# A change to a kernel

A Trainium2 kernel in Tile. Each change is traced through the code before it is run; then its result is given, and at the end why.

## The inputs

From the reference program:

~~~python
D_MODEL = 2048
BATCH = 1
SEQ = 256
DEPTH = 1
DEC_BATCH = 8
DEC_SEQ = 8
PAST_LEN = 2048
PAGE_SIZE = 128
POOL_WIDTH = D_MODEL
POOL_WINDOWS = (2, 4, 8, 16)
POOL_GROUPS = len(POOL_WINDOWS)
POOL_GROUP_DIM = POOL_WIDTH // POOL_GROUPS
POOL_BUF = max(POOL_WINDOWS) - 1
SSM_INNER = 2 * D_MODEL
SSM_HEAD_DIM = 64
SSM_HEADS = SSM_INNER // SSM_HEAD_DIM
SSM_STATE = 128
SSM_GROUPS = 8
SSM_CONV = 4
SSM_CHUNK = 128
SSM_CONV_DIM = SSM_INNER + 2 * SSM_GROUPS * SSM_STATE
MEM_LEN = 256
MEM_HEADS = 4
MEM_HEAD_DIM = D_MODEL // MEM_HEADS
FFN_DIM = 256 * ((8 * D_MODEL // 3 + 255) // 256)
FFN_CONV = 3
IN_WIDTHS = (POOL_WIDTH, SSM_INNER, SSM_CONV_DIM, SSM_HEADS, D_MODEL, D_MODEL)
IN_SPLITS = tuple(int(s) for s in np.cumsum(IN_WIDTHS)[:-1])
N_IN = sum(IN_WIDTHS)
EPS = 1e-6
kernel_name = "pool_ssd_gated_hybrid_decode_step"
~~~

The reference program's inputs, by name, type and shape:

~~~text
x_prompt: float32 [1, 256, 2048]
x_sample: float32 [8, 8, 2048]
state_pool: float32 [1, 8, 15, 2048]
state_ssm_conv: float32 [1, 8, 3, 6144]
state_ssm: float32 [1, 8, 64, 64, 128]
state_ffn_conv: float32 [1, 8, 2, 11264]
cache_mem_k: float32 [1, 8, 256, 4, 512]
cache_mem_v: float32 [1, 8, 256, 4, 512]
mem_prompt: float32 [1, 256, 2048]
norm_mix: float32 [1, 2048]
w_in: float32 [1, 2048, 16448]
w_pool_group: float32 [1, 4, 512, 512]
pool_scale: float32 [1, 2048]
w_pool_out: float32 [1, 2048, 2048]
ssm_conv_w: float32 [1, 4, 6144]
ssm_conv_b: float32 [1, 6144]
ssm_dt_bias: float32 [1, 64]
ssm_a_log: float32 [1, 64]
ssm_d: float32 [1, 64]
ssm_norm: float32 [1, 4096]
w_ssm_out: float32 [1, 4096, 2048]
w_out: float32 [1, 2048, 2048]
norm_mem_q: float32 [1, 2048]
w_mem_q: float32 [1, 2048, 2048]
w_mem_o: float32 [1, 2048, 2048]
norm_mem_kv: float32 [1, 2048]
w_mem_k: float32 [1, 2048, 2048]
w_mem_v: float32 [1, 2048, 2048]
norm_ffn: float32 [1, 2048]
w_ffn_up: float32 [1, 2048, 11264]
ffn_conv_w: float32 [1, 3, 11264]
ffn_conv_b: float32 [1, 11264]
w_ffn_down: float32 [1, 5632, 2048]
norm_final: float32 [2048]
~~~

## The kernel

This version passes the check below. Parts that the changes do not touch are left out, as marked.

~~~python
import math
from contextlib import ExitStack
import numpy as np
import concourse.bacc as bacc
import concourse.bass as bass
import concourse.tile as tile
from concourse import mybir
from concourse.bass_utils import run_bass_kernel_spmd
F32 = mybir.dt.float32
F32R = mybir.dt.float32r
AF = mybir.ActivationFunctionType
ALU = mybir.AluOpType
AX = mybir.AxisListType
PSUM = bass.MemoryType.PSUM
DRAM = bass.MemoryType.DRAM
D = 2048
KC = D // 128
SEQ = 256
NB = 8
NS = 8
T = SEQ + NB * NS
MEM = 256
INNER = 4096
GROUPS = 8
HEADS = 64
CONV_DIM = 6144
FFN = 5632
FC = FFN // 128
MH = 4
HD = 512
EPS = 1e-6
AHEAD = 300
SLABS = [(0, 12), (12, 12), (24, 12), (36, 8)]
V_MKV, V_MIX, V_MQ, V_FFN, V_FIN, V_PS = 0, 16, 32, 48, 64, 80
V_CW = 96
V_CB = V_CW + 4 * 48
V_SN = V_CB + 48
V_D = V_SN + 32
V_FW = V_D + 32
V_FB = V_FW + 3 * 88
V_N = V_FB + 88
C_ID, C_CM, C_SM, C_BM, C_PC = 0, 128, 256, 320, 324
C_N = C_PC + 64
def bcast(ap, shape):
    return ap.broadcast_to(list(shape))
class Kernel:
    def __init__(self, ctx, tc, I, O):
        self.ctx, self.tc, self.nc, self.I, self.O = ctx, tc, tc.nc, I, O
    def pool(self, name, bufs=1, space=None, ctx=None):
        kw = {} if space is None else {"space": space}
        return (ctx or self.ctx).enter_context(
            self.tc.tile_pool(name=name, bufs=bufs, **kw))
    def unit(self, src):
        nc = self.nc
        with self.tc.high_priority(offset=self.ahead):
            raw = self.wraw.tile([128, 1024], F32, tag="raw", name="raw")
            nc.sync.dma_start(out=raw, in_=src)
            wh = self.wsp.tile([128, 1024], F32R, tag="wh", name="wh")
            wl = self.wsp.tile([128, 1024], F32R, tag="wl", name="wl")
            nc.scalar.copy(out=wh, in_=raw)
            nc.vector.tensor_tensor(out=wl, in0=raw, in1=wh.bitcast(F32), op=ALU.subtract)
        return wh, wl
    def mm3(self, out, wh, wl, xh, xl, first, last):
        nc = self.nc
        nc.tensor.matmul(out, lhsT=wh, rhs=xh, start=first, stop=False)
        nc.tensor.matmul(out, lhsT=wh, rhs=xl, start=False, stop=False)
        nc.tensor.matmul(out, lhsT=wl, rhs=xh, start=False, stop=last)
    def acc(self, n=T):
        return self.psa.tile([128, 512], F32, tag="acc", name="acc")[:, :n]
    def misc(self):
        return self.psm.tile([128, 512], F32, tag="misc", name="misc")
    def dense(self, w, n, xh, xl, kc=KC, cols=128, t=T):
        out = self.acc(t)[:cols]
        per = 1024 // cols
        for u in range((kc + per - 1) // per):
            wh, wl = self.unit(w[n, u] if cols == 128 else w)
            for j in range(min(per, kc - u * per)):
                k = u * per + j
                s = slice(j * cols, (j + 1) * cols)
                self.mm3(out, wh[:, s], wl[:, s], xh[:, k, :], xl[:, k, :], k == 0, k == kc - 1)
        return out
    def dense2(self, w, n2, k4s, xh, xl, k0=0):
        a = [self.acc(), self.acc()]
        for ui, u in enumerate(k4s):
            wh, wl = self.unit(w[n2, u])
            for o in range(2):
                for j in range(4):
                    s = slice((o * 4 + j) * 128, (o * 4 + j + 1) * 128)
                    k = k0 + ui * 4 + j
                    self.mm3(a[o], wh[:, s], wl[:, s], xh[:, k, :], xl[:, k, :],
                             ui == 0 and j == 0, ui == len(k4s) - 1 and j == 3)
        return a
    def vec(self, col):
        return self.vecs[:, col:col + 1]
    def split(self, hi, lo, src):
        self.nc.scalar.copy(out=hi, in_=src)
        self.nc.vector.tensor_tensor(out=lo, in0=src, in1=hi.bitcast(F32), op=ALU.subtract)
    def split_gain(self, hi, lo, src, g):
        self.nc.scalar.activation(out=hi, in_=src, func=AF.Copy, scale=g)
        self.nc.vector.scalar_tensor_tensor(out=lo, in0=src, scalar=g, in1=hi.bitcast(F32),
                                            op0=ALU.mult, op1=ALU.subtract)
    def sum_square(self, c, src):
        if c == 0:
            self.parts = []
        if c < KC - 2:
            self.square_into(self.ssum, src, c == 0, T)
            return
        sq = self.small.tile([128, T], F32, tag="sq", name="sq", bufs=2)
        self.nc.scalar.activation(out=sq, in_=src, func=AF.Square)
        self.parts.append(sq)
    def square_into(self, ssum, src, first, n):
        nc = self.nc
        if first:
            nc.scalar.activation(out=ssum, in_=src, func=AF.Square)
            return
        sq = self.small.tile([128, T], F32, tag="sq", name="sq", bufs=2)[:, :n]
        nc.scalar.activation(out=sq, in_=src, func=AF.Square)
        nc.gpsimd.tensor_tensor(out=ssum, in0=ssum, in1=sq, op=ALU.add)
    def rstd(self, out, ssum, ones, n, more=()):
        nc = self.nc
        ps = self.misc()[:, :n]
        sums = [ssum, *more]
        for i, t in enumerate(sums):
            nc.tensor.matmul(ps, lhsT=ones, rhs=t, start=i == 0, stop=i == len(sums) - 1)
        nc.scalar.activation(out=out, in_=ps, func=AF.Ln, bias=self.eps)
        nc.scalar.activation(out=out, in_=out, func=AF.Exp, scale=-0.5)
        t = self.small.tile([128, T], F32, tag="sq", name="newton", bufs=2)[:, :n]
        nc.vector.tensor_tensor(out=t, in0=out, in1=out, op=ALU.mult)
        nc.vector.scalar_tensor_tensor(out=t, in0=ps, scalar=EPS, in1=t, op0=ALU.add, op1=ALU.mult)
        nc.vector.tensor_scalar(out=t, in0=t, scalar1=-0.5, scalar2=1.5, op0=ALU.mult, op1=ALU.add)
        nc.vector.tensor_tensor(out=out, in0=out, in1=t, op=ALU.mult)
    def setup(self):
        nc, I = self.nc, self.I
        self.ahead = 0
        self.wraw = self.pool("wraw", 4)
        self.wsp = self.pool("wsp", 3)
        self.const = self.pool("const")
        self.small = self.pool("small")
        self.dram = self.pool("dram", space=DRAM)
        self.psa = self.pool("psa", 4, PSUM)
        self.psm = self.pool("psm", 4, PSUM)
        self.a0 = self.pool("a0")
        self.xp = self.pool("xp")
        self.vecs = self.const.tile([128, V_N], F32, name="vecs")
        self.cst = self.const.tile([128, C_N], F32, name="cst")
        self.ones_d = self.const.tile([128, 128], F32, name="ones_d")
        self.ones_g = self.const.tile([128, 128], F32, name="ones_g")
        self.eps = self.const.tile([128, 1], F32, name="eps")
        nc.gpsimd.memset(self.ones_d, 1.0 / D)
        nc.gpsimd.memset(self.ones_g, 1.0 / 512)
        nc.gpsimd.memset(self.eps, EPS)
        self.ident = self.cst[:, C_ID:C_ID + 128]
    def transpose(self, out, src, n=128):
        self.nc.tensor.transpose(out, src, self.ident[:n, :n])
    def acts0(self):
        return [self.a0.tile([128, KC, T], F32R, tag=t, name=t) for t in ("a0h", "a0l")]
    def acts1(self):
        return [self.a1.tile([128, KC, T], F32R, tag=t, name=t) for t in ("a1h", "a1l")]
    def mem_and_norm(self, p):
        nc, I, O = self.nc, self.I, self.O
        self.k_dram = self.dram.tile([128, KC, MEM], F32, name="k_dram")
        self.v_dram = self.dram.tile([2, 128, D], F32, name="v_dram")
        self.xnh, self.xnl = self.acts0()
        m = p.tile([128, KC, MEM], F32, name="m")
        x = self.xp.tile([128, KC, T], F32, tag="x", name="x_in")
        self.gain_mkv = self.const.tile([128, KC], F32, name="gain_mkv")
        self.warm = self.const.tile([128, 1], F32, name="warm")
        nc.scalar.copy(out=self.warm, in_=self.eps)
        nc.sync.dma_start(out=self.gain_mkv, in_=I["vecs"][:, V_MKV:V_MKV + KC])
        nc.sync.dma_start(out=m[:, 0:2, :], in_=I["mem"][:, 0:2, :])
        mgh = p.tile([128, KC, MEM], F32R, name="mgh")
        mgl = p.tile([128, KC, MEM], F32R, name="mgl")
        ssm = p.tile([128, MEM], F32, name="ssm")
        sx = p.tile([128, T], F32, name="sx")
        rx = p.tile([128, T], F32, name="rx")
        rm = p.tile([128, MEM], F32, name="rm")
        rt = p.tile([128, 2], F32, name="rt")
        def values(cb, before=lambda u: None):
            a = [self.acc(512), self.acc(512)]
            for u in range(8):
                before(u)
                wh, wl = self.unit(I["w_mem_v"][cb, u])
                for j in range(2):
                    k = 2 * u + j
                    s = slice(j * 512, j * 512 + 512)
                    for mc in range(2):
                        ms = slice(mc * 128, mc * 128 + 128)
                        nc.tensor.matmul(a[mc], lhsT=mgh[:, k, ms], rhs=wh[:, s], start=k == 0, stop=False)
                        nc.tensor.matmul(a[mc], lhsT=mgh[:, k, ms], rhs=wl[:, s], start=False, stop=False)
                        nc.tensor.matmul(a[mc], lhsT=mgl[:, k, ms], rhs=wh[:, s], start=False, stop=k == KC - 1)
            return a
        def values_out(cb, a):
            for mc in range(2):
                v = p.tile([128, 512], F32, tag="v", name="v", bufs=2)
                nc.scalar.activation(out=v, in_=a[mc], func=AF.Copy, scale=rt[:, mc:mc + 1])
                c = slice(cb * 512, cb * 512 + 512)
                nc.scalar.dma_start(out=O["mem_v"][mc * 128:mc * 128 + 128, c], in_=v)
                nc.scalar.dma_start(out=self.v_dram[mc, :, c], in_=v)
        def norm_x():
            self.rstd(rx, sx, self.ones_d, T)
            for k in range(KC):
                xn = p.tile([128, T], F32, tag="xn", name="xn", bufs=2)
                nc.vector.scalar_tensor_tensor(out=xn, in0=x[:, k, :], scalar=self.vec(V_MIX + k), in1=rx,
                                               op0=ALU.mult, op1=ALU.mult)
                self.split(self.xnh[:, k, :], self.xnl[:, k, :], xn)
        kts = {}
        def keys(n):
            h, j = divmod(n, 4)
            if j == 0:
                kts[h] = p.tile([128, 4, MEM], F32, tag="kt", name="kt", bufs=2)
            a = self.dense(I["w_mem_k"], n, mgh, mgl, t=MEM)
            nc.vector.tensor_tensor(out=kts[h][:, j, :], in0=a, in1=rm, op=ALU.mult)
            if j == 3:
                nc.scalar.dma_start(out=O["mem_k"][:, 4 * h:4 * h + 4, :], in_=kts[h])
                nc.scalar.dma_start(out=self.k_dram[:, 4 * h:4 * h + 4, :], in_=kts[h])
        def split_mem(u):
            if u == 1:
                nc.sync.dma_start(out=m[:, 2:4, :], in_=I["mem"][:, 2:4, :])
            if u in (2, 4, 6):
                nc.sync.dma_start(out=m[:, 2 * u:2 * u + 4, :], in_=I["mem"][:, 2 * u:2 * u + 4, :])
            for k in (2 * u, 2 * u + 1):
                self.split_gain(mgh[:, k, :], mgl[:, k, :], m[:, k, :], self.gain_mkv[:, k:k + 1])
            for k in (2 * u, 2 * u + 1):
                self.square_into(ssm, m[:, k, :], k == 0, MEM)
        def square_x(u):
            if u == 0:
                nc.sync.dma_start(out=self.cst, in_=I["cst"])
                nc.sync.dma_start(out=self.vecs, in_=I["vecs"])
            if u % 2 == 0:
                nc.sync.dma_start(out=x[:, 2 * u:2 * u + 4, :], in_=I["x"][:, 2 * u:2 * u + 4, :])
            for k in (2 * u, 2 * u + 1):
                self.square_into(sx, x[:, k, :], k == 0, T)
        def by_token(u):
            square_x(u)
            if u == 1:
                self.rstd(rm, ssm, self.ones_d, MEM)
            if u == 6:
                for mc in range(2):
                    pt = self.misc()[:, :128]
                    self.transpose(pt, rm[:, mc * 128:mc * 128 + 128])
                    nc.vector.tensor_copy(out=rt[:, mc:mc + 1], in_=pt[:, 0:1])
                values_out(0, a0)
# ... lines 243 to 250 left out
    def time_steps(self, s, p):
        nc, I = self.nc, self.I
        self.la_dram = self.dram.tile([HEADS, T], F32, name="la_dram")
        self.el_dram = self.dram.tile([HEADS, T], F32, name="el_dram")
        self.dec_dram = self.dram.tile([HEADS, 10], F32, name="dec_dram")
        self.t_dt = s.tile([128, 3, HEADS], F32, name="t_dt")
        self.t_la = s.tile([128, 3, HEADS], F32, name="t_la")
        self.t_end = s.tile([128, 2, HEADS], F32, name="t_end")
        self.t_wq = s.tile([128, 2, HEADS], F32, name="t_wq")
        self.dec = s.tile([128, HEADS, 10], F32, name="dec")
        if True:
            def tl(n, w=T):
                return p.tile([HEADS, w], F32, name=n)
            hv = tl("hv", 2)
            self.tc.keep_in_program_order(nc.scalar.dma_start(out=hv, in_=I["head_vecs"]))
            na = tl("na", 1)
            nc.scalar.activation(out=na, in_=hv[:, 1:2], func=AF.Exp)
            a = self.dense(I["w_dt"], 0, self.xnh, self.xnl, cols=64)
            xd, u, den, s_, s2, q, dt, la, lb = (tl(n) for n in ("xd", "u", "den", "s_", "s2", "q", "dt", "la", "lb"))
            nc.scalar.activation(out=xd, in_=a, func=AF.Identity, bias=hv[:, 0:1])
            nc.vector.tensor_scalar_mul(u, xd, -1.0)
            nc.vector.tensor_tensor(out=u, in0=xd, in1=u, op=ALU.max)
            nc.scalar.activation(out=u, in_=u, func=AF.Exp, scale=-1.0)
            nc.vector.tensor_scalar_add(den, u, 2.0)
            nc.vector.reciprocal(out=den, in_=den)
# ... lines 276 to 284 left out
            def seg(t, j):
                if j == 0:
                    return t[:, :SEQ].rearrange("p (c t) -> p c t", c=2)
                return t[:, SEQ:].rearrange("p (c t) -> p c t", c=NB)
# ... lines 289 to 312 left out
            wq = p.tile([HEADS, 2, 4, 32], F32, name="wq")
# ... lines 314 to 331 left out
            def v3(a_, j):
                return a_.rearrange("p (j h) -> p j h", j=j)
# ... lines 334 to 339 left out
    def ssd_setup(self, s):
        nc = self.nc
        self.ext = [s.tile([128, 356], F32, name=f"ext{i}") for i in range(3)]
        for e in self.ext:
            nc.gpsimd.memset(e, 0.0)
        self.ei = 0
        self.xds = s.tile([128, 512], F32, name="xds")
        self.gs_ = s.tile([128, 8, 64], F32, name="gs_")
        nc.gpsimd.memset(self.xds[64:], 0.0)
        nc.gpsimd.memset(self.gs_[64:], 0.0)
    def xbc(self, s, g):
        nc, I, O = self.nc, self.I, self.O
        r = {}
        def job(i):
            if i == 0:
                r["prev"] = s.tile([128, 6, NB, 3], F32, tag="cprev", name="cprev", bufs=1)
                nc.sync.dma_start(out=r["prev"], in_=I["state_conv"][g])
                r["new"] = s.tile([128, 6, 9, 3], F32, tag="cnew", name="cnew", bufs=1)
                r["B"] = s.tile([128, T], F32, tag="B", name="B", bufs=2)
                r["C"] = s.tile([128, T + 24], F32, tag="C", name="C", bufs=2)
                r["x"] = s.tile([128, 4, T], F32, tag="x", name="x", bufs=2)
# ... lines 361 to 369 left out
            ca = s.tile([128, 348], F32, tag="ca", name="ca", bufs=2)
# ... lines 371 to 384 left out
    def ssd(self, s, g, r):
        nc, I, O = self.nc, self.I, self.O
# ... lines 387 to 389 left out
        def heads(ap):
            return ap.rearrange("p (h d) -> p h d", h=8)
        def by_token():
            Bt, Ct = r["B"], r["C"]
            el = v["el"] = s.tile([128, 4, 192], F32, tag="el", name="el")
# ... lines 395 to 398 left out
            for j in range(3):
                n = 128 if j < 2 else 64
                e = s.tile([128, 8, 128], F32, tag="g", name="g", bufs=2) if j < 2 else self.gs_
# ... lines 402 to 404 left out
            bt = v["bt"] = s.tile([128, 2, 128], F32, tag="bt", name="bt")
# ... lines 406 to 409 left out
            cbm = s.tile([128, T], F32, tag="cbm", name="cbm")
# ... lines 411 to 428 left out
        def x_by_token():
            xs = r["x"]
            for j in range(2):
                ps = self.misc()
                for c in range(4):
                    self.transpose(ps[:, c * 128:c * 128 + 128], xs[:, c, j * 128:j * 128 + 128])
                d = s.tile([128, 512], F32, tag="xd", name="xd", bufs=2)
                nc.vector.tensor_tensor(out=heads(d), in0=heads(ps), in1=bcast(self.t_dt[:, j, hs].unsqueeze(2), [128, 8, 64]), op=ALU.mult)
                w = s.tile([128, 512], F32, tag="xw", name="xw", bufs=2)
                nc.gpsimd.tensor_tensor(out=heads(w), in0=heads(d), in1=bcast(self.t_end[:, j, hs].unsqueeze(2), [128, 8, 64]), op=ALU.mult)
                v["xd"].append(d)
                v["xw"].append(w)
        def sample_by_token():
            xs = r["x"]
            ps = self.misc()
            for c in range(4):
                self.transpose(ps[:64, c * 128:c * 128 + 128], xs[:, c, SEQ:T])
            nc.vector.tensor_tensor(out=heads(self.xds[:64]), in0=heads(ps[:64]),
                                    in1=bcast(self.t_dt[:64, 2, hs].unsqueeze(2), [64, 8, 64]), op=ALU.mult)
            v["xd"].append(self.xds)
        def quad_copies(q):
            Bt, xs = r["B"], r["x"]
            ss = slice(SEQ + 32 * q, SEQ + 32 * q + 32)
            xq = v["xq"] = s.tile([128, 4, 4, 32], F32, tag="xq", name="xq")
            nc.gpsimd.tensor_copy(out=xq, in_=bcast(xs[:, :, ss].unsqueeze(2), [128, 4, 4, 32]))
            bq = v["bq"] = s.tile([128, 4, 32], F32, tag="bq", name="bq")
            nc.gpsimd.tensor_copy(out=bq, in_=bcast(Bt[:, ss].unsqueeze(1), [128, 4, 32]))
        def quads(q):
# ... lines 457 to 460 left out
            xf = s.tile([128, 512], F32, tag="ye", name="xf")
            nc.vector.tensor_tensor(out=heads(xf), in0=heads(ps), in1=bcast(self.t_wq[:, q, hs].unsqueeze(2), [128, 8, 64]), op=ALU.mult)
            xr = v["xr"] = s.tile([128, 512], F32R, tag="xr", name="xr")
# ... lines 464 to 468 left out
            br = v["br"] = s.tile([128, 128], F32R, tag="br", name="br")
            nc.scalar.copy(out=br, in_=ps[:, :128])
            nc.vector.tensor_tensor(out=br[64:], in0=ps[64:, :128], in1=br[64:].bitcast(F32), op=ALU.subtract)
        def states():
            bt, xw = v["bt"], v["xw"]
            s0 = v["s0"] = s.tile([128, 512], F32, tag="s0", name="s0")
            fin = s.tile([128, 512], F32, tag="fin", name="fin")
            ps = self.misc()
            nc.tensor.matmul(ps, lhsT=bt[:, 0], rhs=xw[0], start=True, stop=True)
            nc.scalar.copy(out=s0, in_=ps)
            ps = self.misc()
            nc.tensor.matmul(ps, lhsT=bt[:, 1], rhs=xw[1], start=True, stop=True)
            nc.gpsimd.tensor_tensor(out=heads(fin), in0=heads(s0), in1=bcast(self.dec[:, hs, 1:2], [128, 8, 64]), op=ALU.mult)
            nc.vector.tensor_tensor(out=fin, in0=fin, in1=ps, op=ALU.add)
            nc.scalar.dma_start(out=O["ssm_prompt"][g], in_=fin)
        def diagonal():
            xs, xd, gt = r["x"], v["xd"], v["gt"]
            y = v["y"] = s.tile([128, 4, T], F32, tag="y", name="y")
# ... lines 487 to 496 left out
        def off_prompt():
            s0, Ct, el = v["s0"], r["C"], v["el"]
            yo = v["yo"] = s.tile([128, 4, 192], F32, tag="yo", name="yo")
            ps = self.misc()
            for c in range(4):
                cs = slice(c * 128, c * 128 + 128)
                nc.tensor.matmul(ps[:, cs], lhsT=s0[:, cs], rhs=Ct[:, 128:256], start=True, stop=True)
            nc.vector.tensor_tensor(out=yo[:, :, :128], in0=ps.rearrange("p (c t) -> p c t", c=4), in1=el[:, :, :128], op=ALU.mult)
        def load_states(i):
            t = v["hin"][i] = s.tile([128, 2, 512], F32, tag="hin", name="hin", bufs=3)
            nc.sync.dma_start(out=t, in_=I["state_ssm"][g, i])
        def off_sample(q):
            Ct = r["C"]
            pq = self.misc()
            for j in range(4):
                b = 4 * q + j
                nc.tensor.matmul(pq[32 * j:32 * j + 32, :], lhsT=Ct[:, SEQ + 8 * b:SEQ + 8 * b + 32],
                                 rhs=v["hin"][b // 2][:, b % 2, :], start=True, stop=True)
            ye = v["ye"] = s.tile([128, 512], F32, tag="ye", name="ye")
            nc.scalar.copy(out=ye, in_=pq)
        def off_sample_out(q):
            ye, yo, el = v["ye"], v["yo"], v["el"]
            pt = self.misc()
            for c in range(4):
                self.transpose(pt[:, c * 128:c * 128 + 128], ye[:, c * 128:c * 128 + 128])
            qs = slice(128 + 32 * q, 160 + 32 * q)
            nc.vector.tensor_tensor(out=yo[:, :, qs].rearrange("p c (b t) -> p c b t", b=4),
                                    in0=pt.rearrange("p (c b t) -> p c b t", c=4, b=4)[:, :, :, :8],
                                    in1=el[:, :, qs].rearrange("p c (b t) -> p c b t", b=4), op=ALU.mult)
        def update(i):
# ... lines 527 to 530 left out
            for k in range(2):
                j = C_BM + (b + k) % 4
                sb = s.tile([128, 128], F32R, tag="sb", name="sb", bufs=2)
# ... lines 534 to 538 left out
        def add_off():
            nc.gpsimd.tensor_tensor(out=v["y"][:, :, 128:], in0=v["y"][:, :, 128:], in1=v["yo"], op=ALU.add)
# ... lines 541 to 555 left out
    def gate(self, s, g, v, c):
        nc = self.nc
        if c == 0:
            v["ssum"] = s.tile([128, T], F32, tag="ssum", name="ssum")
        y = v["y"]
        a = self.dense(self.I["w_z"], 4 * g + c, self.xnh, self.xnl)
        z = s.tile([128, T], F32, tag="z", name="z", bufs=1)
        nc.scalar.activation(out=z, in_=a, func=AF.Silu)
        nc.vector.tensor_tensor(out=y[:, c], in0=y[:, c], in1=z, op=ALU.mult)
        self.square_into(v["ssum"], y[:, c], c == 0, T)
    def group_norm(self, s, g, v):
        nc, y = self.nc, v["y"]
        r = s.tile([128, T], F32, tag="ry", name="ry")
        self.rstd(r, v["ssum"], self.ones_g, T)
        yh = s.tile([128, 4, T], F32R, tag="yh", name="yh")
        yl = s.tile([128, 4, T], F32R, tag="yl", name="yl")
        for c in range(4):
            nc.vector.scalar_tensor_tensor(out=y[:, c], in0=y[:, c], scalar=self.vec(V_SN + 4 * g + c), in1=r,
                                           op0=ALU.mult, op1=ALU.mult)
            self.split(yh[:, c], yl[:, c], y[:, c])
        v["yhl"] = (yh, yl)
    def ssm_out(self, g, v, n2):
        nc = self.nc
        for o, a in enumerate(self.dense2(self.I["w_ssm_out"], n2, [g], *v["yhl"])):
            dst = self.accs[:, 2 * n2 + o]
            if g == 0:
                nc.scalar.copy(out=dst, in_=a)
            else:
                nc.vector.tensor_tensor(out=dst, in0=dst, in1=a, op=ALU.add)
    def gate_pool(self, s, c):
        nc = self.nc
        a = self.dense(self.I["w_gp"], c, self.xnh, self.xnl)
        t = s.tile([128, T], F32, tag="z", name="gp", bufs=1)
        nc.scalar.activation(out=t, in_=a, func=AF.Sigmoid)
        nc.scalar.dma_start(out=self.gp_dram[:, c], in_=t)
    def mixer_ssd(self):
        self.gp_dram = self.dram.tile([128, KC, T], F32, name="gp_dram")
        with ExitStack() as st:
            tp = self.pool("tables", ctx=st)
            with ExitStack() as st2:
                p = self.pool("mem", ctx=st2)
                jobs = self.mem_and_norm(p)
                for j in jobs[:8]:
                    j()
                tables = self.time_steps(tp, p)
                for j in jobs[8:]:
                    j()
                tables()
            self.accs = self.xp.tile([128, KC, T], F32, tag="x", name="accs")
            s = self.pool("ssd", ctx=st)
            self.ssd_setup(s)
            r, jobs = self.xbc(s, 0)
            for j in jobs:
                j()
            prev = None
            for g in range(GROUPS):
                v, steps = self.ssd(s, g, r)
                if g + 1 < GROUPS:
                    r, jobs = self.xbc(s, g + 1)
                else:
                    jobs = [lambda c=c: self.gate_pool(s, c) for c in range(6)]
                if prev is not None:
                    jobs = jobs + [lambda n=n, g=g, p=prev: self.ssm_out(g - 1, p, n) for n in range(8)]
                jobs = jobs + [lambda c=c, g=g, v=v: self.gate(s, g, v, c) for c in range(4)]
                if prev is None:
                    steps = {i: [f for k in ks for f in steps.get(k, [])] for i, ks in
                             enumerate([(1,), (2,), (3,), (4,), (5,), (6, 7, 9, 10, 12), (13,), (15,)])}
                for i, j in enumerate(jobs):
                    j()
                    if i == 0 and prev is not None:
                        self.group_norm(s, g - 1, prev)
                    for f in steps.get(i, []):
                        f()
                prev = v
            self.gate_pool(s, 6)
            self.group_norm(s, GROUPS - 1, prev)
            self.gate_pool(s, 7)
            self.gate_pool(s, 8)
            for n in range(8):
                self.ssm_out(GROUPS - 1, prev, n)
    def mixer_pool(self):
        nc, I, O = self.nc, self.I, self.O
        ph, pl = self.acts1()
        with ExitStack() as st:
            s = self.pool("poolp", ctx=st)
            prev = s.tile([128, KC, NB, 15], F32, name="pprev")
            nc.sync.dma_start(out=prev, in_=I["state_pool"])
            new = s.tile([128, KC, 9, 15], F32, name="pnew")
            exts = [s.tile([128, 463], F32, name=f"pext{i}") for i in range(2)]
            for e in exts:
                nc.gpsimd.memset(e, 0.0)
            def window(k):
                dh = s.tile([128, 4, T], F32R, tag="dh", name="dh")
                dl = s.tile([128, 4, T], F32R, tag="dl", name="dl")
                w = 2 << k
                for i in range(4):
# ... lines 652 to 654 left out
                    es = e[:, 271:455].rearrange("p (b t) -> p b t", b=NB)
                    nc.gpsimd.tensor_copy(out=es[:, :, :15], in_=prev[:, c])
                    nc.scalar.copy(out=e[:, 15:271], in_=a[:, :SEQ])
                    nc.scalar.copy(out=es[:, :, 15:], in_=a[:, SEQ:].rearrange("p (b t) -> p b t", b=NB))
                    nc.gpsimd.tensor_copy(out=new[:, c], in_=e[:, 256:463].rearrange("p (b t) -> p b t", b=9)[:, :, :15])
                    cur, lo = e, 0
                    for j in range(k + 1):
                        d = 1 << j
                        t = s.tile([128, 455], F32, tag=f"ws{j % 2}", name="ws")
                        eng = nc.vector if j > 1 else nc.gpsimd
                        eng.tensor_tensor(out=t[:, lo + d:], in0=cur[:, lo + d:455], in1=cur[:, lo:455 - d], op=ALU.add)
                        cur, lo = t, lo + d
                    nc.vector.tensor_tensor(out=cur[:, 15:31], in0=cur[:, 15:31], in1=self.cst[:, C_PC + 16 * k:C_PC + 16 * k + 16], op=ALU.mult)
                    df = s.tile([128, T], F32, tag="df", name="df", bufs=2)
                    nc.vector.scalar_tensor_tensor(out=df[:, :SEQ], in0=cur[:, 15:271], scalar=1.0 / w, in1=e[:, 15:271],
                                                   op0=ALU.mult, op1=ALU.subtract)
                    nc.vector.scalar_tensor_tensor(out=df[:, SEQ:].rearrange("p (b t) -> p b t", b=NB),
                                                   in0=cur[:, 271:455].rearrange("p (b t) -> p b t", b=NB)[:, :, 15:],
                                                   scalar=1.0 / w, in1=es[:, :, 15:], op0=ALU.mult, op1=ALU.subtract)
                    self.split(dh[:, i], dl[:, i], df)
                return dh, dl
            def mix(k, d):
                for n2 in range(2):
                    for o, a in enumerate(self.dense2(I["w_pool_group"][k], n2, [0], *d)):
                        c = 4 * k + 2 * n2 + o
                        self.split_gain(ph[:, c], pl[:, c], a, self.vec(V_PS + c))
# ... lines 681 to 685 left out
            for c in range(KC):
                a = self.dense(I["w_gs"], c, self.xnh, self.xnl)
                t = s.tile([128, T], F32, tag="z", name="gs", bufs=1)
                nc.scalar.activation(out=t, in_=a, func=AF.Sigmoid)
                nc.gpsimd.tensor_tensor(out=self.accs[:, c], in0=self.accs[:, c], in1=t, op=ALU.mult)
                if c == 0:
                    mix(0, d)
# ... lines 693 to 696 left out
            for c in range(KC):
                if c % 4 == 0:
                    sg = s.tile([128, 4, T], F32, tag="sg", name="sg", bufs=2)
                    nc.sync.dma_start(out=sg, in_=self.gp_dram[:, c:c + 4])
                a = self.dense(I["w_pool_out"], c, ph, pl)
                t = sg[:, c % 4]
                nc.vector.tensor_tensor(out=t, in0=t, in1=a, op=ALU.mult)
                nc.gpsimd.tensor_tensor(out=t, in0=t, in1=self.accs[:, c], op=ALU.add)
                self.split(mh[:, c], ml[:, c], t)
        return mh, ml
    def residual(self, c, a, gain, hl):
        nc = self.nc
        nc.vector.tensor_tensor(out=self.x[:, c], in0=self.x[:, c], in1=a, op=ALU.add)
        if gain is not None:
            self.split_gain(hl[0][:, c], hl[1][:, c], self.x[:, c], self.vec(gain + c))
        self.sum_square(c, self.x[:, c])
    def mixer_out(self, mh, ml):
        nc, I = self.nc, self.I
        self.x = self.xp.tile([128, KC, T], F32, tag="x", name="x")
        for q in range(4):
            nc.sync.dma_start(out=self.x[:, 4 * q:4 * q + 4], in_=I["x"][:, 4 * q:4 * q + 4])
        hl = self.acts1()
        self.ssum = self.late.tile([128, T], F32, tag="ssum", name="ssum")
        for c in range(KC):
            self.residual(c, self.dense(I["w_out"], c, mh, ml), V_MQ, hl)
        return hl
    def next_rstd(self):
        r = self.late.tile([128, T], F32, tag="rx", name="rx")
        self.rstd(r, self.ssum, self.ones_d, T, self.parts)
        return r
    def attention(self, xh, xl):
        nc, I, O = self.nc, self.I, self.O
        sc = 1.0 / math.sqrt(HD)
        oh, ol = self.acts0()
        with ExitStack() as st:
            s = self.pool("att", ctx=st)
            qs = [s.tile([128, 4, NB, 32], F32, name=f"qs{i}") for i in range(2)]
            for t in qs:
                nc.gpsimd.memset(t, 0.0)
            rx = []
            def softmax(ps):
                m = s.tile([128, 4], F32, tag="m", name="m", bufs=4)
                p = s.tile([128, MEM], F32, tag="p", name="p", bufs=4)
                nc.vector.reduce_max(out=m[:, 0:1], in_=ps[:, :MEM], axis=AX.X)
                nc.vector.tensor_scalar_mul(m[:, 1:2], m[:, 0:1], -sc)
                nc.scalar.activation(out=p, in_=ps[:, :MEM], func=AF.Exp, bias=m[:, 1:2], scale=sc, accum_out=m[:, 2:3])
                nc.vector.reciprocal(out=m[:, 3:4], in_=m[:, 2:3])
                nc.vector.tensor_scalar_mul(p, p, m[:, 3:4])
                return p
            def queries(h, v):
                def job(dc):
                    if dc == 0:
                        v["qt"] = s.tile([128, 4, SEQ], F32, tag="qt", name="qt", bufs=2)
                        v["kt"] = s.tile([128, 4, MEM], F32, tag="kt", name="kt", bufs=2)
                        v["vt"] = s.tile([128, 2, HD], F32, tag="vt", name="vt", bufs=1)
                        nc.sync.dma_start(out=v["kt"], in_=self.k_dram[:, 4 * h:4 * h + 4, :])
                        nc.sync.dma_start(out=v["vt"], in_=self.v_dram[:, :, h * HD:h * HD + HD].rearrange("j p d -> p j d"))
                    a = self.dense(I["w_mem_q"], 4 * h + dc, xh, xl)
                    if not rx:
                        rx.append(self.next_rstd())
                    r = rx[0]
                    nc.vector.tensor_tensor(out=v["qt"][:, dc], in0=a[:, :SEQ], in1=r[:, :SEQ], op=ALU.mult)
                    nc.vector.tensor_tensor(out=qs[h % 2][:, dc, :, :NS], in0=a[:, SEQ:].rearrange("p (b t) -> p b t", b=NB),
                                            in1=r[:, SEQ:].rearrange("p (b t) -> p b t", b=NB), op=ALU.mult)
                return [lambda dc=dc: job(dc) for dc in range(4)]
            def steps(h, v):
                v["p"] = [None] * 4
                def scores():
                    for j in range(2):
                        ps = self.misc()
                        for dc in range(4):
                            nc.tensor.matmul(ps[:, :MEM], lhsT=v["qt"][:, dc, j * 128:j * 128 + 128], rhs=v["kt"][:, dc],
                                             start=dc == 0, stop=dc == 3)
                        v["p"][j] = softmax(ps)
                def load_k(q):
                    v["kc", q] = []
                    for dh in range(2):
                        kc = s.tile([128, 4, 2, MEM], F32, tag="kv", name="kc", bufs=2)
                        nc.sync.dma_start(out=kc, in_=I["cache_k"][h, q, dh])
                        v["kc", q].append(kc)
                def load_v(q):
                    v["vc", q] = []
                    for mc in range(2):
                        vc = s.tile([128, 4, 512], F32, tag="kv", name="vc", bufs=2)
                        nc.sync.dma_start(out=vc, in_=I["cache_v"][h, q, mc])
                        v["vc", q].append(vc)
                def scores_sample(q):
                    ps = self.misc()
                    for dc in range(4):
                        for b in range(4):
                            nc.tensor.matmul(ps[32 * b:32 * b + 32, :MEM], lhsT=qs[h % 2][:, dc, 4 * q + b],
                                             rhs=v["kc", q][dc // 2][:, b, dc % 2], start=dc == 0, stop=dc == 3)
                    v["p"][2 + q] = softmax(ps)
                def transposes():
                    pt = v["pt"] = s.tile([128, 2, 512], F32, tag="pt", name="pt", bufs=1)
                    for mc in range(2):
                        ps = self.misc()
                        for j in range(4):
                            self.transpose(ps[:, j * 128:j * 128 + 128], v["p"][j][:, mc * 128:mc * 128 + 128])
                        nc.scalar.copy(out=pt[:, mc], in_=ps)
                def values():
                    for dc in range(4):
                        ps = self.misc()[:, :SEQ]
                        for mc in range(2):
                            nc.tensor.matmul(ps, lhsT=v["vt"][:, mc, dc * 128:dc * 128 + 128], rhs=v["pt"][:, mc, :SEQ],
                                             start=mc == 0, stop=mc == 1)
                        self.split(oh[:, 4 * h + dc, :SEQ], ol[:, 4 * h + dc, :SEQ], ps)
                def values_sample(q):
                    ps = self.misc()
                    for mc in range(2):
                        for b in range(4):
                            o = SEQ + 128 * q + 32 * b
                            nc.tensor.matmul(ps[32 * b:32 * b + 32, :], lhsT=v["pt"][:, mc, o:o + 32], rhs=v["vc", q][mc][:, b],
                                             start=mc == 0, stop=mc == 1)
                    os_ = v["os", q] = s.tile([128, 512], F32, tag="os", name="os", bufs=1)
                    nc.scalar.copy(out=os_, in_=ps)
                def values_out(q):
                    ps = self.misc()
                    for dc in range(4):
                        self.transpose(ps[:, dc * 128:dc * 128 + 128], v["os", q][:, dc * 128:dc * 128 + 128])
                    src = ps.rearrange("p (c b t) -> p c b t", c=4, b=4)[:, :, :, :NS]
                    cs = slice(SEQ + 32 * q, SEQ + 32 * q + 32)
                    self.split(oh[:, 4 * h:4 * h + 4, cs].rearrange("p c (b t) -> p c b t", b=4),
                               ol[:, 4 * h:4 * h + 4, cs].rearrange("p c (b t) -> p c b t", b=4), src)
# ... lines 821 to 830 left out
            def part(c2, u):
                if u == 0:
                    acc[c2] = [self.acc(), self.acc()]
                wh, wl = self.unit(I["w_mem_o"][c2, u])
                for o in range(2):
                    for j in range(4):
                        sl = slice((o * 4 + j) * 128, (o * 4 + j + 1) * 128)
                        k = 4 * u + j
                        self.mm3(acc[c2][o], wh[:, sl], wl[:, sl], oh[:, k], ol[:, k], k == 0, k == KC - 1)
                if u == 3:
                    if not hl:
                        hl.extend(self.acts1())
                    for o in range(2):
                        self.residual(2 * c2 + o, acc[c2][o], V_FFN, hl)
            pending = []
            for h in range(MH):
                v = {}
                for j in queries(h, v):
                    j()
                    for _ in range(2 if len(pending) > 4 else 1):
                        if pending:
                            for f in pending.pop(0):
# ... lines 853 to 862 left out
    def ffn(self, xh, xl):
        nc, I, O = self.nc, self.I, self.O
        rxs = []
        with ExitStack() as st:
            s = self.pool("ffn", ctx=st)
            ext = [s.tile([128, 348], F32, name=f"fext{i}") for i in range(4)]
            for e in ext:
                nc.gpsimd.memset(e, 0.0)
            def b3(ap, n=NB):
                return ap.rearrange("p (b t) -> p b t", b=n)
            def up(si):
# ... lines 874 to 876 left out
                else:
                    hl = [s.tile([128, 12, T], F32R, tag=t, name=t) for t in ("fh", "fl")]
                prev = s.tile([128, 2, 12, NB, 2], F32, tag="fprev", name="fprev", bufs=1)
                new = s.tile([128, 2, 12, 9, 2], F32, tag="fnew", name="fnew", bufs=1)
                nc.sync.dma_start(out=prev[:, :, :n], in_=I["state_ffn"][:, :, i0:i0 + n])
                for i in range(n):
                    parts = []
                    for v in range(2):
                        c = v * FC + i0 + i
                        a = self.dense(I["w_up"], c, xh, xl)
                        if not rxs:
                            rxs.append(self.next_rstd())
                        rx = rxs[0]
                        e = ext[(2 * i + v) % 4]
                        es = b3(e[:, 258:338])
                        nc.gpsimd.tensor_copy(out=es[:, :, :2], in_=prev[:, v, i])
                        nc.vector.tensor_tensor(out=e[:, 2:258], in0=a[:, :SEQ], in1=rx[:, :SEQ], op=ALU.mult)
                        nc.vector.tensor_tensor(out=es[:, :, 2:], in0=b3(a[:, SEQ:]), in1=b3(rx[:, SEQ:]), op=ALU.mult)
                        nc.gpsimd.tensor_copy(out=new[:, v, i], in_=b3(e[:, 256:346], 9)[:, :, :2])
                        ca = s.tile([128, 338], F32, tag="fca", name="fca", bufs=4)
                        nc.scalar.activation(out=ca[:, :336], in_=e[:, :336], func=AF.Identity,
                                             scale=self.vec(V_FW + c), bias=self.vec(V_FB + c))
                        for j in range(1, 3):
                            nc.vector.scalar_tensor_tensor(out=ca[:, :336], in0=e[:, j:j + 336], scalar=self.vec(V_FW + 88 * j + c),
                                                           in1=ca[:, :336], op0=ALU.mult, op1=ALU.add)
                        if v == 0:
                            nc.scalar.activation(out=ca[:, :336], in_=ca[:, :336], func=AF.Silu)
                        parts.append(ca)
                    ac = s.tile([128, T], F32, tag="ac", name="ac", bufs=2)
                    g_, v_ = parts
                    nc.vector.tensor_tensor(out=ac[:, :SEQ], in0=g_[:, :SEQ], in1=v_[:, :SEQ], op=ALU.mult)
                    nc.vector.tensor_tensor(out=b3(ac[:, SEQ:]), in0=b3(g_[:, 258:338])[:, :, :NS], in1=b3(v_[:, 258:338])[:, :, :NS], op=ALU.mult)
                    self.split(hl[0][:, i], hl[1][:, i], ac)
                nc.scalar.dma_start(out=O["ffn"][:, :, i0:i0 + n], in_=new[:, :, :n])
                return hl
            def down(si, hl):
                i0, n = SLABS[si]
                last = si == len(SLABS) - 1
                if last:
                    self.tc.keep_in_program_order(nc.scalar.activation(out=self.warm, in_=self.eps, func=AF.Ln))
                    self.ssum = self.late.tile([128, T], F32, tag="ssum", name="ssum")
                for c2 in range(KC // 2):
                    for o, a in enumerate(self.dense2(I["w_down"], c2, range(i0 // 4, (i0 + n) // 4), *hl)):
                        c = 2 * c2 + o
                        if last:
                            self.residual(c, a, None, None)
                            nc.scalar.activation(out=self.x[:, c], in_=self.x[:, c], func=AF.Copy, scale=self.vec(V_FIN + c))
                        else:
                            nc.vector.tensor_tensor(out=self.x[:, c], in0=self.x[:, c], in1=a, op=ALU.add)
            hl = up(0)
            for si in range(1, len(SLABS)):
                h2 = up(si)
                down(si - 1, hl)
                hl = h2
            down(len(SLABS) - 1, hl)
    def final(self):
        nc, O = self.nc, self.O
        rx = self.next_rstd()
        for c in range(KC):
            eng = nc.gpsimd if c % 3 == 2 else nc.vector
            eng.tensor_tensor(out=self.x[:, c], in0=self.x[:, c], in1=rx, op=ALU.mult)
            if c % 2:
                (nc.sync if c % 4 == 1 else nc.scalar).dma_start(out=O["y"][:, c - 1:c + 1], in_=self.x[:, c - 1:c + 1])
    def run(self):
        self.setup()
        self.mixer_ssd()
        with ExitStack() as st:
            self.a1 = self.pool("a1", ctx=st)
            self.late = self.pool("late", ctx=st)
            m = self.mixer_pool()
            hl = self.mixer_out(*m)
            hl = self.attention(*hl)
            self.ffn(*hl)
            self.final()
def dense_layout(w):
    k, n = w.shape
    return w.reshape(k // 1024, 8, 128, n // 128, 128).transpose(3, 0, 2, 1, 4).reshape(n // 128, k // 1024, 128, 1024)
def dense2_layout(w):
    k, n = w.shape
    return w.reshape(k // 512, 4, 128, n // 256, 2, 128).transpose(3, 0, 2, 4, 1, 5).reshape(n // 256, k // 512, 128, 1024)
def fm(a):
    return a.T.reshape(a.shape[1] // 128, 128, a.shape[0]).transpose(1, 0, 2)
def vcol(v):
    return v.reshape(-1, 128).T
def constants():
    c = np.zeros((128, C_N), np.float32)
    c[:, C_ID:C_ID + 128] = np.eye(128)
    c[:, C_CM:C_CM + 128] = np.triu(np.ones((128, 128)))
    for b in range(NB):
        c[8 * b:8 * b + 8, C_SM + 8 * b:C_SM + 8 * b + 8] = np.triu(np.ones((8, 8)))
    for r in range(128):
        c[r, C_BM + (r % 32) // 8] = 1.0
    for k in range(4):
        w = 2 << k
        c[:, C_PC + 16 * k:C_PC + 16 * k + 16] = w / np.minimum(np.arange(16) + 1, w)
    return c
def prepare(i):
# ... lines 974 to 979 left out
    r["x"] = fm(np.concatenate([i["x_prompt"][0], i["x_sample"].reshape(NB * NS, D)], 0))
    r["mem"] = fm(i["mem_prompt"][0])
    cw = i["ssm_conv_w"][0].reshape(4, 48, 128)[:, perm]
    cb = i["ssm_conv_b"][0].reshape(48, 128)[perm]
    cols = [vcol(i[n].reshape(-1)) for n in ("norm_mem_kv", "norm_mix", "norm_mem_q", "norm_ffn", "norm_final", "pool_scale")]
    cols += [cw.reshape(4 * 48, 128).T, cb.T, vcol(i["ssm_norm"][0]), vcol(np.repeat(i["ssm_d"][0], 64)),
             i["ffn_conv_w"][0].reshape(3 * 88, 128).T, vcol(i["ffn_conv_b"][0])]
    r["vecs"] = np.concatenate(cols, 1)
    r["head_vecs"] = np.stack([i["ssm_dt_bias"][0], i["ssm_a_log"][0]], 1)
    r["cst"] = constants()
    r["w_mem_v"] = i["w_mem_v"][0].reshape(8, 2, 128, 4, 512).transpose(3, 0, 2, 1, 4).reshape(4, 8, 128, 1024)
    r["w_mem_k"] = dense_layout(i["w_mem_k"][0])
    r["w_u"] = dense_layout(w_in[:, 0:2048])
# ... lines 993 to 1013 left out
OUTS = {
# ... lines 1015 to 1040 left out
def body(tc, I, O):
    with ExitStack() as ctx:
        Kernel(ctx, tc, I, O).run()
def kernel(**inputs):
    nc = bacc.Bacc("TRN2", target_bir_lowering=False, num_devices=1)
    arrays, I, O = {}, {}, {}
    for n, a in prepare(inputs).items():
        arrays[f"in_{n}_dram"] = a
        I[n] = nc.dram_tensor(f"in_{n}_dram", a.shape, mybir.dt.from_np(a.dtype), kind="ExternalInput").ap()
    for n, shape in OUTS.items():
        O[n] = nc.dram_tensor(f"out_{n}_dram", shape, F32, kind="ExternalOutput").ap()
    with tile.TileContext(nc) as tc:
        body(tc, I, O)
    r = run_bass_kernel_spmd(nc, [arrays], core_ids=[0])
    return finish({n: np.asarray(r.results[0][f"out_{n}_dram"]) for n in OUTS})
~~~

## The check

Each version is built for the chip and then run in the instruction-level simulator with its race detector on. The run must end, and the outputs must be finite and agree with the reference within bounds. A version can fail by a data race, a semaphore race, a deadlock, NaN or inf, wrong values, a read of memory that it has not written, or a refusal by the build. The simulator fills memory that was never written with NaN and refuses most reads of bytes that still belong to an earlier tile. Tile gives a tile its slot at its first write; tiles of one tag take their slots in the order in which the code first writes them, while other ready work may be reordered; a deadlock over slots is found when the kernel is built.

## Change 1, to the kernel above

~~~diff
--- before.py
+++ after.py
@@ -50,15 +50,18 @@
         kw = {} if space is None else {"space": space}
         return (ctx or self.ctx).enter_context(
             self.tc.tile_pool(name=name, bufs=bufs, **kw))
-    def unit(self, src):
+    def unit(self, src, parts=1):
         nc = self.nc
         with self.tc.high_priority(offset=self.ahead):
             raw = self.wraw.tile([128, 1024], F32, tag="raw", name="raw")
-            nc.sync.dma_start(out=raw, in_=src)
             wh = self.wsp.tile([128, 1024], F32R, tag="wh", name="wh")
             wl = self.wsp.tile([128, 1024], F32R, tag="wl", name="wl")
-            nc.scalar.copy(out=wh, in_=raw)
-            nc.vector.tensor_tensor(out=wl, in0=raw, in1=wh.bitcast(F32), op=ALU.subtract)
+            cs = [slice(i * 1024 // parts, (i + 1) * 1024 // parts) for i in range(parts)]
+            for c in cs:
+                nc.sync.dma_start(out=raw[:, c], in_=src[:, c])
+            for c in cs:
+                nc.scalar.copy(out=wh[:, c], in_=raw[:, c])
+                nc.vector.tensor_tensor(out=wl[:, c], in0=raw[:, c], in1=wh[:, c].bitcast(F32), op=ALU.subtract)
         return wh, wl
     def mm3(self, out, wh, wl, xh, xl, first, last):
         nc = self.nc
@@ -116,18 +119,20 @@
         sq = self.small.tile([128, T], F32, tag="sq", name="sq", bufs=2)[:, :n]
         nc.scalar.activation(out=sq, in_=src, func=AF.Square)
         nc.gpsimd.tensor_tensor(out=ssum, in0=ssum, in1=sq, op=ALU.add)
-    def rstd(self, out, ssum, ones, n, more=()):
+    def rstd(self, out, ssum, ones, n, more=(), copy=None):
         nc = self.nc
         ps = self.misc()[:, :n]
         sums = [ssum, *more]
         for i, t in enumerate(sums):
             nc.tensor.matmul(ps, lhsT=ones, rhs=t, start=i == 0, stop=i == len(sums) - 1)
-        nc.scalar.activation(out=out, in_=ps, func=AF.Ln, bias=self.eps)
-        nc.scalar.activation(out=out, in_=out, func=AF.Exp, scale=-0.5)
+        nc.vector.tensor_scalar_add(out, ps, EPS)
+        nc.gpsimd.tensor_scalar(out=out, in0=out, scalar1=-0.5, scalar2=None, op0=ALU.pow)
         t = self.small.tile([128, T], F32, tag="sq", name="newton", bufs=2)[:, :n]
         nc.vector.tensor_tensor(out=t, in0=out, in1=out, op=ALU.mult)
         nc.vector.scalar_tensor_tensor(out=t, in0=ps, scalar=EPS, in1=t, op0=ALU.add, op1=ALU.mult)
         nc.vector.tensor_scalar(out=t, in0=t, scalar1=-0.5, scalar2=1.5, op0=ALU.mult, op1=ALU.add)
+        if copy is not None:
+            nc.vector.tensor_tensor(out=copy, in0=out, in1=t, op=ALU.mult)
         nc.vector.tensor_tensor(out=out, in0=out, in1=t, op=ALU.mult)
     def setup(self):
         nc, I = self.nc, self.I
@@ -145,10 +150,11 @@
         self.cst = self.const.tile([128, C_N], F32, name="cst")
         self.ones_d = self.const.tile([128, 128], F32, name="ones_d")
         self.ones_g = self.const.tile([128, 128], F32, name="ones_g")
-        self.eps = self.const.tile([128, 1], F32, name="eps")
+        nc.gpsimd.memset(self.ones_g, 1.0 / 512)
         nc.gpsimd.memset(self.ones_d, 1.0 / D)
-        nc.gpsimd.memset(self.ones_g, 1.0 / 512)
-        nc.gpsimd.memset(self.eps, EPS)
+        ps = self.misc()
+        for _ in range(16):
+            nc.tensor.matmul(ps[:, :128], lhsT=self.ones_g, rhs=self.ones_g, start=True, stop=True)
         self.ident = self.cst[:, C_ID:C_ID + 128]
     def transpose(self, out, src, n=128):
         self.nc.tensor.transpose(out, src, self.ident[:n, :n])
@@ -164,10 +170,8 @@
         m = p.tile([128, KC, MEM], F32, name="m")
         x = self.xp.tile([128, KC, T], F32, tag="x", name="x_in")
         self.gain_mkv = self.const.tile([128, KC], F32, name="gain_mkv")
-        self.warm = self.const.tile([128, 1], F32, name="warm")
-        nc.scalar.copy(out=self.warm, in_=self.eps)
-        nc.sync.dma_start(out=self.gain_mkv, in_=I["vecs"][:, V_MKV:V_MKV + KC])
-        nc.sync.dma_start(out=m[:, 0:2, :], in_=I["mem"][:, 0:2, :])
+        nc.scalar.dma_start(out=self.gain_mkv, in_=I["vecs"][:, V_MKV:V_MKV + KC])
+        nc.scalar.dma_start(out=m[:, 0:2, :], in_=I["mem"][:, 0:2, :])
         mgh = p.tile([128, KC, MEM], F32R, name="mgh")
         mgl = p.tile([128, KC, MEM], F32R, name="mgl")
         ssm = p.tile([128, MEM], F32, name="ssm")
@@ -179,7 +183,7 @@
             a = [self.acc(512), self.acc(512)]
             for u in range(8):
                 before(u)
-                wh, wl = self.unit(I["w_mem_v"][cb, u])
+                wh, wl = self.unit(I["w_mem_v"][cb, u], 2 if cb == 0 and u < 2 else 1)
                 for j in range(2):
                     k = 2 * u + j
                     s = slice(j * 512, j * 512 + 512)
@@ -720,9 +724,9 @@
         for c in range(KC):
             self.residual(c, self.dense(I["w_out"], c, mh, ml), V_MQ, hl)
         return hl
-    def next_rstd(self):
+    def next_rstd(self, copy=None):
         r = self.late.tile([128, T], F32, tag="rx", name="rx")
-        self.rstd(r, self.ssum, self.ones_d, T, self.parts)
+        self.rstd(r, self.ssum, self.ones_d, T, self.parts, copy)
         return r
     def attention(self, xh, xl):
         nc, I, O = self.nc, self.I, self.O
@@ -913,7 +917,6 @@
                 i0, n = SLABS[si]
                 last = si == len(SLABS) - 1
                 if last:
-                    self.tc.keep_in_program_order(nc.scalar.activation(out=self.warm, in_=self.eps, func=AF.Ln))
                     self.ssum = self.late.tile([128, T], F32, tag="ssum", name="ssum")
                 for c2 in range(KC // 2):
                     for o, a in enumerate(self.dense2(I["w_down"], c2, range(i0 // 4, (i0 + n) // 4), *hl)):
@@ -931,12 +934,15 @@
             down(len(SLABS) - 1, hl)
     def final(self):
         nc, O = self.nc, self.O
-        rx = self.next_rstd()
-        for c in range(KC):
-            eng = nc.gpsimd if c % 3 == 2 else nc.vector
-            eng.tensor_tensor(out=self.x[:, c], in0=self.x[:, c], in1=rx, op=ALU.mult)
-            if c % 2:
-                (nc.sync if c % 4 == 1 else nc.scalar).dma_start(out=O["y"][:, c - 1:c + 1], in_=self.x[:, c - 1:c + 1])
+        ps = self.misc()[:, :T]
+        rx = self.next_rstd(copy=ps)
+        for c, n, eng in ((0, 1, nc.vector), (2, 1, nc.gpsimd), (1, 1, nc.vector), (3, 1, nc.gpsimd), (4, 2, nc.vector),
+                          (8, 2, nc.gpsimd), (6, 2, nc.vector), (10, 2, nc.vector), (14, 2, nc.gpsimd), (12, 2, nc.vector)):
+            x = self.x[:, c:c + n]
+            eng.tensor_tensor(out=x, in0=x, in1=bcast((ps if eng is nc.vector else rx).unsqueeze(1), [128, n, T]), op=ALU.mult)
+            if n == 2 or c in (1, 3):
+                b = c - (2 - n)
+                (nc.sync if c % 4 < 2 else nc.scalar).dma_start(out=O["y"][:, b:b + 2], in_=self.x[:, b:b + 2])
     def run(self):
         self.setup()
         self.mixer_ssd()
~~~

### Trace

1. Hunks in order.
 - `unit`: new `parts`; DMA, copy and subtract are issued per column slice of `raw`, `wh`, `wl`.
 - `rstd`: Ln/Exp on ScalarE become a VectorE add of EPS and a GpSimd `pow`; optional `copy` output.
 - `setup`: `self.eps` removed, memsets reordered, one `misc` tile takes 16 matmuls.
 - `mem_and_norm`: `self.warm` removed; `gain_mkv` and `m[:, 0:2, :]` load from the scalar queue.
 - `values`: `parts` is 2 for cb 0, u 0 and 1.
 - `next_rstd`: passes `copy`.
 - `down`: the warm Ln goes.
 - `final`: a PSUM copy of the factor, a new order of products and stores.

2. `unit`, parts=1. `cs` is the single slice 0:1024, so each instruction covers what it covered before. `src[:, c]` needs a second dimension of 1024. `dense_layout` and `dense2_layout` end in `(…, 128, 1024)` and `w_mem_v` in `.reshape(4, 8, 128, 1024)`. `w_dt` comes whole with cols=64; its layout line in `prepare` is left out. Its 16·64 columns were loaded straight into `raw` [128, 1024], which agrees with a two-dimensional source, though the unseen line has the last word.

3. `unit`, parts=2. The slices are 0:512 and 512:1024; together they write all 1024 columns of `raw`, `wh` and `wl`. Can the matmul meet an unwritten half? For j=0, `s` is 0:512 and for j=1 it is 512:1024, each lying inside one written half. The subtract reads `wh[:, c]`, written by `nc.scalar.copy(out=wh[:, c], in_=raw[:, c])` just above it, and Tile records that dependency. Slicing before `bitcast(F32)` keeps four-byte elements on both sides. First writes still come raw, wh, wl per call, one slot each, so 4 raw and 3 wh/wl buffers turn over as before.

4. `rstd`, operands. `nc.vector.tensor_scalar_add(out, ps, EPS)` has one PSUM input and an SBUF output. The Trainium skill's PSUM page bars GpSimd from PSUM, so does the `pow` ever touch it? Its input and output are both `out`; the printed callers pass `rm`, `rx`, group_norm's `r` and the late `rx`, all from SBUF pools. `ps` itself is read only by VectorE. The immediate form with `scalar2=None` uses a single op; the skill does not list which ALU ops GpSimd accepts, which leaves a small build risk.

5. `rstd`, values. out = (ms+EPS)^-0.5; ms is a mean of squares, so the base is at least about 1e-6 and no NaN arises. Newton then forms t = out²·(ps+EPS), −0.5t+1.5, out·t, correcting a rough power. The same function is computed as with Ln and Exp.

6. `rstd`, slots. The newton tile shares tag `sq` (2 buffers) with the squares. In by_token at u=1 the squares for k=2,3 come first, then newton, then k=4 later. Could a GpSimd add sit ahead of the `pow` and block it? An add of a later square needs a square first written after newton's tile, which itself follows the `pow`; earlier adds depend only on earlier squares. No cycle. With `more`, the two held `parts` are read by the matmuls, and only then does newton need a slot; those matmuls precede the `pow` and do not depend on it.

7. `copy`. The order is `copy = out*t`, then `out = out*t`. The copy reads `out` before the in-place overwrite, so both get the same product. Its output is F32 in PSUM from two SBUF inputs on VectorE; the PSUM page allows VectorE writes of four-byte types.

8. `setup`. `ones_g` is memset before the matmuls read it. Each matmul writes 128 columns of one bank with start and stop set; nothing reads the result, so nothing stale is consumed. The next user of that slot is separated by Tile's release. All sixteen are on TensorE into one tile; the PSUM page says MATMULs complete in program order. psa 4 plus psm 4 is 8 banks, unchanged.

9. Removed names. Who still reads `self.eps` or `self.warm`? The printed readers were the Ln bias, the copy to `warm` and the Ln in `down`; all go together. `ones_d` is still memset. The left-out parts of time_steps and mem_and_norm cannot be searched.

10. Moved loads. `gain_mkv` and `m[:, 0:2]` change queue only. `split_gain` and `square_into` read them afterwards, under Tile's completion waits; `m[:, 2:4]` still loads at u=1 and 4:8 at u=2, disjoint from the moved slice.

11. `final`, PSUM tiles. The copy tile is requested first but takes its slot at its first write, after the matmul into rstd's own `misc`. The copy's first write depends through `t` on the last read of rstd's own `misc`, so the two are not live together. Does any other engine touch the copy's bank? Only VectorE writes it and reads it, because GpSimd gets `rx` through `(ps if eng is nc.vector else rx)`. Were the identity test false for VectorE, it would merely use `rx`, the same values.

12. `final`, loop. First trip: c=0, n=1, [128,1,320] times the factor broadcast to [128,1,320], no store. Then c=2 on GpSimd, c=1 with b=0 storing y[0:2], c=3 with b=2 storing y[2:4]. A middle trip, c=6, n=2, has b=6 and stores 6:8; the last, c=12, stores 12:14. The products cover 0,2,1,3,4–5,8–9,6–7,10–11,14–15,12–13: every column once. Stores begin at 0,2,4,8,6,10,14,12: every output pair once. c=0 and 2 are scaled before the stores at 1 and 3. Each VectorE product has one PSUM input, within the limit of one.

13. Down's last slab. Removing the Ln removes only its ordering entry; `warm` fed no output. `residual` squares x before the `V_FIN` scaling, which is untouched.

14. Weighing. No fault follows from the printed lines. The riskiest new access is the PSUM factor read in `final`, closed by `nc.vector.tensor_tensor(out=copy, in0=out, in1=t, op=ALU.mult)` preceding it and by the engine selection that keeps GpSimd on `rx`. Residual doubt lies in GpSimd `pow` at build and in unseen uses of removed names. The forecast is a pass.

Verdict before the run: it passes the check (chance of passing: 87 in 100).

### Result

The version was refused by the build.

~~~text
AssertionError: tensor_scalar on nc.gpsimd: op0=pow and op1=bypass must each be one of bypass, add, subtract, mult, max, min, is_equal, is_gt, is_ge, is_le, is_lt, the Pool engine's TENSOR_SCALAR op set (neuron-cc: NCC_IXCG966 "Instruction engine check failed (Pool)"; a bit-vector op pair is a Vector-engine-only form there, NCC_IBIR766). not_equal and the bit-vector ops run on nc.vector.tensor_scalar; divide, pow, mod and abs_max on neither engine's tensor_scalar
  line 249, in mem_and_norm: values_out(1, values(1, by_token))
  line 185, in values: before(u)
  line 240, in by_token: self.rstd(rm, ssm, self.ones_d, MEM)
  line 129, in rstd: nc.gpsimd.tensor_scalar(out=out, in0=out, scalar1=-0.5, scalar2=None, op0=ALU.pow)
~~~

## Trying a fix

The build refuses `nc.gpsimd.tensor_scalar` with `op0=pow` and `op1=bypass`, reached through `by_token`, where at u=1 `self.rstd(rm, ssm, self.ones_d, MEM)` is built. The message lists the operations that the Pool form takes; `pow` is absent, and its last sentence refuses `pow` on VectorE's `tensor_scalar` too. Change 1 set this off by replacing Ln and Exp with the `pow` line; step 4 only suspected a build risk there. A repair has to supply (mean square + EPS)^-0.5 from engines that have it, as Newton's start. Changing the engine cannot. ScalarE's Ln and Exp can, and since `tensor_scalar_add` has already added EPS, Ln needs no bias tile, so `self.eps` stays removed. No other printed line uses `pow`; all callers share `rstd`.

~~~diff
--- before.py
+++ after.py
@@ -127,5 +127,6 @@
             nc.tensor.matmul(ps, lhsT=ones, rhs=t, start=i == 0, stop=i == len(sums) - 1)
         nc.vector.tensor_scalar_add(out, ps, EPS)
-        nc.gpsimd.tensor_scalar(out=out, in0=out, scalar1=-0.5, scalar2=None, op0=ALU.pow)
+        nc.scalar.activation(out=out, in_=out, func=AF.Ln)
+        nc.scalar.activation(out=out, in_=out, func=AF.Exp, scale=-0.5)
         t = self.small.tile([128, T], F32, tag="sq", name="newton", bufs=2)[:, :n]
         nc.vector.tensor_tensor(out=t, in0=out, in1=out, op=ALU.mult)
~~~

The refused operation is gone. Ln reads `out`, which already holds ps + EPS in SBUF, and Exp with scale -0.5 gives the factor that the passing kernel gave, before the same Newton step. No tile or slot is added. The refusal came early in the build, so later parts of change 1 are still untried: the PSUM factor in `final`, its broadcasts, and any left-out reader of `self.eps`. Those look sound, so a pass is likely. Chance of passing: 87 in 100.

The patched version passed the check.

The run confirms that the refused power was the only bar: the patched version builds and passes the check (it was not run on a chip). The patch cures the fault. It gives up forming the power off ScalarE, the part of change 1 that took Ln and Exp out of `rstd`; EPS is still added on VectorE and `self.eps` stays removed. A Sqrt on ScalarE followed by VectorE's `reciprocal`, in the same place, is another possible start for Newton (not run).

## Why change 1 failed

The deciding rule comes from the message: each op of a `tensor_scalar` must be in the set that the engine it is issued to takes for that instruction, whatever memory its operands lie in, and on Pool the build tests this as the instruction is created. Before the change the power was formed on ScalarE by two activations.

On a chip. The build refuses this version, so no program exists and nothing reaches a chip.

The trace in hindsight. Step 4 went wrong. It stood on the right line and saw "a small build risk", then moved on. Step 14 repeated it as "Residual doubt" and forecast a pass. The assumption was that an op name in `ALU` is valid on the engine that it is issued to. Step 5 went on to argue values for an instruction that could not be built.

The printed code held a warning short of proof. Every op passed to GpSimd in the printed lines of the passing kernel is an add, a mult, a copy or a memset. `ALU.pow` on Pool was thus an op that no printed line had issued before (the VectorE write of `copy` to PSUM was also new, but the patched version keeps it and passes), and it stands in `rstd`, which every printed norm calls, so a refusal would be met on the first one. Steps 7 and 12 hold on recount.

To carry over. When a change moves arithmetic to another engine or brings in a new op, check each ALU op against what that engine's instruction accepts, not only its operands' memory. On Pool, by this message, `tensor_scalar` takes bypass, add, subtract, mult, max, min and the listed comparisons, and pow is on neither Pool's nor the Vector engine's `tensor_scalar`.
